# A change to a kernel

A Trainium2 kernel in Tile for eight cores. Each change is traced through the code before it is run; then its result is given, and at the end why.

## The inputs

From the reference program:

~~~python
D_MODEL = 2048
BATCH = 1
SEQ = 512
DEPTH = 1
PLE_DIM = 256
SG_HEADS = 4
SG_HEAD_DIM = 128
SG_WIDTH = SG_HEADS * SG_HEAD_DIM
SG_CHUNK = 128
SC_GROUPS = 4
SC_GROUP_DIM = 128
SC_WIDTH = SC_GROUPS * SC_GROUP_DIM
SC_KERNEL = 3
GDN_HEADS = 8
GDN_HEAD_DIM = 128
GDN_WIDTH = GDN_HEADS * GDN_HEAD_DIM
GDN_CONV = 4
GDN_CHUNK = 64
MIX_WIDTH = SG_WIDTH + SC_WIDTH + GDN_WIDTH
D_FF = 4 * D_MODEL
EPS = 1e-6
IN_SIZES = (2 * SG_WIDTH, 3 * SC_WIDTH, 3 * GDN_WIDTH, GDN_WIDTH, GDN_HEADS, GDN_HEADS)
IN_COLS = int(sum(IN_SIZES))
IN_SPLITS = [int(s) for s in np.cumsum(IN_SIZES)[:-1]]
kernel_name = "hybrid_sgu_shortconv_gdn_block"
_first_inputs = setup_float32
_narrow_inputs = setup_float32
~~~

The reference program's inputs, by name, type and shape, before any split over the cores:

~~~text
x: bfloat16 [1, 512, 2048]
p: bfloat16 [1, 1, 512, 256]
norm_mix: bfloat16 [1, 2048]
w_in: bfloat16 [1, 2048, 6672]
sg_ln_g: bfloat16 [1, 512]
sg_ln_b: bfloat16 [1, 512]
sg_w: bfloat16 [1, 4, 128, 128]
sg_b: bfloat16 [1, 4, 128]
sc_conv: bfloat16 [1, 3, 512]
gdn_conv: bfloat16 [1, 4, 3072]
gdn_a_log: bfloat16 [1, 8]
gdn_dt_bias: bfloat16 [1, 8]
gdn_norm: bfloat16 [1, 128]
out_norm_a: bfloat16 [1, 512]
out_norm_b: bfloat16 [1, 512]
w_o: bfloat16 [1, 2048, 2048]
norm_ffn: bfloat16 [1, 2048]
w_ff1: bfloat16 [1, 2048, 8192]
w_ff2: bfloat16 [1, 8192, 2048]
norm_ple: bfloat16 [1, 2048]
w_ple_gate: bfloat16 [1, 2048, 2048]
w_ple_proj: bfloat16 [1, 256, 2048]
norm_final: bfloat16 [2048]
~~~

## The kernel

This version passes the check below. Parts that the changes do not touch are left out, as marked.

~~~python
import math
from collections import deque
import numpy as np
import ml_dtypes
from concourse import mybir, bass
BF = mybir.dt.bfloat16
F32 = mybir.dt.float32
OP = mybir.AluOpType
AF = mybir.ActivationFunctionType
G8 = [list(range(8))]
ALL = ("core_a", "core_b", "hbm")
PAIR = ("core_a", "core_b")
EPS = 1e-6
def input_shard_spec():
    return {
        "sg_ln_g": (None, PAIR),
        "sg_ln_b": (None, PAIR),
        "sg_w": (None, PAIR, None, None),
        "sg_b": (None, PAIR, None),
        "sc_conv": (None, None, PAIR),
        "gdn_a_log": (None, ALL),
        "gdn_dt_bias": (None, ALL),
# ... lines 23 to 29 left out
R_SC, R_GN, R_OA, R_OB, R_SB, R_NF, R_PLE, R_B = 0, 3, 4, 5, 6, 7, 9, 25
def constants():
    i = np.arange(128)
    I, J = i[:, None], i[None, :]
    c = {}
    c["ident"] = (I == J).astype(np.float32)
    c["ident2"] = c["ident"]
    for s in range(7):
        c["m%d" % s] = ((I >> (s + 1) == J >> (s + 1)) & ((I >> s) & 1 == 1) & ((J >> s) & 1 == 0)).astype(np.float32)
    c["tril"] = (J <= I).astype(np.float32)
    c["triu"] = (I <= J).astype(np.float32)
    c["pair"] = (I % 32 == J % 32).astype(np.float32)
    c["up"] = np.where(J > I, 1e30, 0).astype(np.float32)
    names = list(c)
    return names, np.stack([c[n] for n in names], 1).astype(ml_dtypes.bfloat16)
def kernel(tc, ins, outs):
    nc = tc.nc
    out = outs[0]
    PE, DV, AC, PO, SP = nc.tensor, nc.vector, nc.scalar, nc.gpsimd, nc.sync
    pid = SP.partition_id()
    pidv = DV.partition_id()
    pidp = PO.partition_id()
    pida = AC.partition_id()
    with tc.sbuf_pool(name="big", bufs=1) as big, tc.sbuf_pool(name="sb", bufs=1) as sb, tc.psum_pool(name="ps", bufs=1) as pp:
        BANKS = {"A": (0, 2), "B": (2, 4), "C": (6, 2)}
        def bank(name, tag, dt=F32):
            first, n = BANKS[tag]
            return pp.tile([128, 512 if dt == F32 else 1024], dt, name=name, tag=tag, bufs=n, offset=first * 2048)
        def one_bank(name, i):
            return pp.tile([128, 512], F32, name=name, offset=i * 2048)
        def st(shape, dt, name, **kw):
            return sb.tile(shape, dt, name=name, **kw)
        def at(off, shape, name, dt=BF, **kw):
            return big.tile(shape, dt, name=name, offset=off, **kw)
        def after(waiter, earlier):
            tc.add_manual_dep(waiter.ins, earlier.ins.name, mybir.DependencyInfo(mybir.DependencyClass.Sync, mybir.DependencyReason.DATA), reason="paced load")
        onesb = st([128, 128], BF, "onesb")
        DV.memset(onesb[:], 1.0)
        onec = st([128, 1], F32, "onec")
# ... lines 69 to 78 left out
        def keep_busy(n):
            for _ in range(n):
                PE.matmul(dumb[:], lhsT=dum[:, 0:128], rhs=dum[:], start=True, stop=True)
        with tc.manual_schedule(engines={mybir.EngineType.PE, mybir.EngineType.Activation, mybir.EngineType.DVE, mybir.EngineType.Pool}):
            keep_busy(10)
            cn, cb = constants()
            cbd = nc.inline_tensor(cb, "cbd")
# ... lines 86 to 94 left out
            C = {n: cbt[:, j - 2, :] for j, n in enumerate(cn) if j >= 2}
# ... lines 96 to 98 left out
            def wload(off, col, n, name, dyn):
                t = at(off, [128, 16, n], name)
                SP.dma_start(out=t[:], in_=wbig[:, :, bass.ds(col + dyn * n, n)])
                return t
            w_ab = st([128, 16, 16], BF, "w_ab")
            SP.dma_start(out=w_ab[:], in_=wbig[:, :, 6656:6672])
            wk = at(32896, [128, 16, 128], "wk")
            for hf in range(2):
                SP.dma_start(out=wk[:, hf * 8:hf * 8 + 8, :], in_=wbig[:, hf * 8:hf * 8 + 8, bass.ds(3584 + pid * 128, 128)])
            SP.dma_start(out=cbt[:], in_=cbd[:, 2:, :])
            SP.dma_start(out=prmG[:], in_=ins["gdn_conv"][0].rearrange("j (s h c) -> j s h c", s=3, h=8)[:, :, bass.ds(pid, 1), :].rearrange("j s o c -> j s (o c)"))
            wv = wload(32896 + 8192, 4608, 128, "wv", pid)
            wq = wload(32896 + 4096, 2560, 128, "wq", pid)
            hp = pid // 2
            wz = wload(32896 + 12288, 5632, 128, "wz", pid)
            wsg = at(49280, [128, 16, 2, 128], "wsg")
            for j in range(2):
                SP.dma_start(out=wsg[:, :, j, :], in_=wbig[:, :, bass.ds(512 * j + hp * 128, 128)])
            wsc = at(65792, [128, 16, 3, 128], "wsc")
            for j in (1, 2, 0):
# ... lines 119 to 124 left out
            def load_ff1(i):
                return SP.dma_start(out=wf1[i][:], in_=ins["w_ff1"][0].rearrange("(k p) c -> p k c", p=128)[:, :, i * 256:(i + 1) * 256])
# ... lines 127 to 150 left out
            def rsq(o, i):
                PO.tensor_tensor(out=o, in0=i, in1=mhalf[:, 0:o.shape[-1]], op=OP.pow)
            def param_cols(prm, n, name, tag="A"):
                b = bank(name + "b", tag, BF)
                PE.transpose(b[:, 0:n], prm[:], ident[0:n, 0:n])
                t = st([128, n], F32, name)
                DV.tensor_copy(out=t[:], in_=b[:, 0:n])
                return t
# ... lines 159 to 163 left out
            for i in range(4):
# ... lines 165 to 172 left out
                for j in (0, 1, 3, 2):
                    for t in range(4):
                        PE.matmul(ssb[:, t:t + 1], lhsT=sqx[:, 4 * i + j, t * 128:(t + 1) * 128], rhs=onesb[:, 0:1], start=False, stop=(i == 3 and j == 2 and t == 3))
                keep_busy(4 if i < 3 else 1)
            ab = bank("ab", "C")
            def ab_mm(i):
                for k in range(16):
                    PE.matmul(ab[:, i * 16:i * 16 + 16], lhsT=xnT[:, k, 2 + i * 128:2 + i * 128 + 128], rhs=w_ab[:, k, :], start=(k == 0), stop=(k == 15))
            for i in range(4):
                ab_mm(i)
            sst = st([128, 4], F32, "sst")
            DV.tensor_scalar(out=sst[:], in0=ssb[:, 0:4], scalar1=1.0 / 2048, scalar2=EPS, op0=OP.mult, op1=OP.add)
            rx = st([128, 4], F32, "rx")
            rsq(rx[:], sst[:])
            sgw_raw = st([128, 128], BF, "sgw_raw")
            PO.dma_start(out=sgw_raw[:], in_=ins["sg_w"][0, 0])
# ... lines 189 to 196 left out
            th_ = (pidp % 2) * 256
            def xh_copy(q):
                AC.copy(out=xh[:, q * 4:q * 4 + 4, :], in_=xnT[:, q * 4:q * 4 + 4, bass.ds(tha, 258)])
            xh_copy(0)
            xh_copy(1)
            def rows_diag(r, n):
                dd = at(147712, [128, 4, 128], "rsd", tag="rsd", bufs=2)
                for c in range(n):
                    DV.tensor_scalar(out=dd[:, c, :], in0=ident, scalar1=r[:, c:c + 1], scalar2=None, op0=OP.mult)
                return dd
            def rows_mm(dd, n, name, tag):
                w = bank(name + "rw", tag)
                for c in range(n):
                    PE.matmul(w[:, c * 128:(c + 1) * 128], lhsT=onesb[:], rhs=dd[:, c, :], start=True, stop=True)
                return w
            def sum_cols(sq, n, name, tag):
                b = bank(name + "ss", tag)
                for c in range(n):
                    PE.matmul(b[:, c:c + 1], lhsT=sq[:, c * 128:(c + 1) * 128], rhs=onesb[:, 0:1], start=True, stop=True)
                return b[:, 0:n]
            dgc = st([128, 15, 128], BF, "dgc")
            rdx = rows_diag(rx, 4)
            abv = ab[:, 0:64].rearrange("p (i c) -> p i c", c=16)
            av = st([128, 4], F32, "av")
            bv = st([128, 4], F32, "bv")
            DV.tensor_tensor(out=av[:].unsqueeze(2), in0=abv[:, :, bass.ds(pidv, 1)], in1=rx[:].unsqueeze(2), op=OP.mult)
            DV.tensor_scalar(out=av[:], in0=av[:], scalar1=dtb[:, 0:1], scalar2=None, op0=OP.add)
            na = st([128, 4], F32, "na")
            DV.scalar_tensor_tensor(out=na[:], in0=av[:], scalar=-1.0, in1=av[:], op0=OP.mult, op1=OP.min)
            DV.tensor_tensor(out=bv[:].unsqueeze(2), in0=abv[:, :, bass.ds(pidv + 8, 1)], in1=rx[:].unsqueeze(2), op=OP.mult)
            ea = st([128, 4], F32, "ea")
            AC.activation(out=ea[:], in_=na[:], func=AF.Exp)
            la = st([128, 4], F32, "la")
            AC.activation(out=la[:], in_=ea[:], func=AF.Ln, bias=onec[:])
            spv = st([128, 4], F32, "spv")
            DV.scalar_tensor_tensor(out=spv[:], in0=av[:], scalar=0.0, in1=la[:], op0=OP.max, op1=OP.add)
            gv = st([128, 4], F32, "gv")
            DV.tensor_scalar(out=gv[:], in0=spv[:], scalar1=eal[:], scalar2=-1.0, op0=OP.mult, op1=OP.mult)
            todo = deque()
            owed = [0.0]
            def fill(us):
                owed[0] += us
                while todo and owed[0] > 0:
                    cost, f = todo.popleft()
                    owed[0] -= cost
                    f()
                if not todo:
                    owed[0] = 0.0
            def need(key):
                while key not in V:
                    fill(0.01 - owed[0])
            def later(cost, f):
                todo.append((cost, f))
            V = {}
            def mm_job(name, n_mm, cost, mm, tag="A"):
                def step(i):
                    def f():
                        if i == 0:
                            V[name] = bank(name, tag)
                        mm(V[name], i)
                    return f
                return [(cost, step(i)) for i in range(n_mm)]
            def proj_job(w, name):
                return mm_job(name, 16, 0.263, lambda b, k: PE.matmul(b[:], lhsT=w[:, k, :], rhs=xnT[:, k, 2:514], start=(k == 0), stop=(k == 15)))
            def silu2(y, name):
                th = at(143616, [128, 512], "th", tag="th", bufs=2)
                AC.activation(out=th[:], in_=y, func=AF.Tanh, scale=0.5)
                o = st([128, 512], BF, name)
                DV.scalar_tensor_tensor(out=o[:], in0=th[:], scalar=1.0, in1=y, op0=OP.add, op1=OP.mult)
                return o
            def pre_(name):
                pre = st([128, 515], BF, "pre", tag="pre", bufs=2)
                DV.memset(pre[:, 0:3], 0.0)
                DV.tensor_tensor(out=pre[:, 3:515], in0=V[name + "p"][:], in1=rrow[:, 2:514], op=OP.mult)
                V[name + "pre"] = pre
            def cv_(s, name):
                pre = V[name + "pre"]
                cv = bank(name + "cv", "A")
                for j in range(4):
                    PE.matmul(cv[:], lhsT=dgc[:, 4 * s + j, :], rhs=pre[:, j:j + 512], start=(j == 0), stop=(j == 3))
                V[name + "2"] = silu2(cv[:], name + "2")
            def sq_(name):
                sq = at(145664, [128, 512], "sq", tag="sq", bufs=2)
                AC.activation(out=sq[:], in_=V[name + "2"][:], func=AF.Square)
                V[name + "sq"] = sq
            def tok(src, name, tag):
                b = bank(name, tag, BF)
                for c in range(4):
                    PE.transpose(b[:, c * 128:(c + 1) * 128], src[:, c * 128:(c + 1) * 128], ident)
                return b[:, 0:512].rearrange("p (c d) -> p c d", c=4)
            def bc(col):
                return col.unsqueeze(2).broadcast_to([128, 4, 128])
            CH = [slice(c * 128, (c + 1) * 128) for c in range(4)]
# ... lines 290 to 299 left out
            def vt_():
                vt = tok(V["v2"], "vt", "C")
                DV.tensor_tensor(out=vk[:, :, 0:128], in0=vt, in1=bc(V["hbr"][:]), op=OP.mult)
                V["vt"] = vt
            def q_ss():
                b = sum_cols(V["qsq"][:], 4, "q", "C")
                bq = st([128, 4], F32, "bq")
                DV.tensor_scalar(out=bq[:], in0=b, scalar1=4 * EPS, scalar2=128 * EPS, op0=OP.add, op1=OP.mult)
                V["bq"] = bq
            def own():
                rh = st([128, 258], BF, "rh")
                PO.tensor_copy(out=rh[:], in_=rrow[:, bass.ds(th_, 258)])
                rh2 = st([128, 258], BF, "rh2")
                PO.tensor_tensor(out=rh2[:], in0=rh[:], in1=rh[:], op=OP.mult)
                rxh = st([128, 2], F32, "rxh")
                PO.tensor_copy(out=rxh[:], in_=rx[:, bass.ds((pidp % 2) * 2, 2)])
                V.update(rh=rh, rh2=rh2, rxh=rxh)
            def uv_mm(b, i):
                n, k = i // 16, i % 16
                PE.matmul(b[:, n * 256:(n + 1) * 256], lhsT=xh[:, k, 2 + n * 128:2 + n * 128 + 128], rhs=wsg[:, k, :, :].rearrange("p a b -> p (a b)"), start=(k == 0), stop=(k == 15))
            def qk_():
                qn = V["q2"]
                qe = at(134400, [128, 512], "qe")
# ... lines 323 to 335 left out
            ujob = mm_job("uv", 32, 0.132, uv_mm)
            def params_b():
                V["pcB"] = param_cols(prmB, R_B, "pcB", "C")
                for j in range(3):
                    PO.tensor_scalar(out=dgc[:, 12 + j, :], in0=ident, scalar1=V["pcB"][:, R_SC + j:R_SC + j + 1], scalar2=None, op0=OP.mult)
                sgm = st([128, 128], BF, "sgm")
                PO.tensor_tensor(out=sgm[:], in0=sgw_raw[:], in1=C["tril"], op=OP.mult)
                V["sgm"] = sgm
            def z_():
                zs = st([128, 512], BF, "zs")
                DV.tensor_tensor(out=zs[:], in0=V["zb"][:], in1=rrow[:, 2:514], op=OP.mult)
                z2 = silu2(zs[:], "z2")
                zg = at(137472, [128, 512], "zg")
                DV.tensor_scalar(out=zg[:], in0=z2[:], scalar1=V["pcB"][:, R_GN:R_GN + 1], scalar2=0.5, op0=OP.mult, op1=OP.mult)
                V["zg"] = zg
            def sgw_t():
                b = bank("sgwT", "C", BF)
                PE.transpose(b[:, 0:128], V["sgm"][:], ident)
                sgwT = st([128, 128], BF, "sgwT")
                AC.copy(out=sgwT[:], in_=b[:, 0:128])
                V["sgwT"] = sgwT
# ... lines 357 to 367 left out
            ysc = st([128, 256], BF, "ysc")
            def g_a():
                uv = V["uv"]
                for n in range(2):
# ... lines 372 to 384 left out
            def g_c():
                for n in range(2):
                    DV.tensor_scalar(out=vh[:, n, :], in0=g2[:, n, 1, :], scalar1=mv[:, n, 0:1], scalar2=rl[:, n:n + 1], op0=OP.subtract, op1=OP.mult)
                for j, op in ((0, OP.mult), (1, OP.add)):
                    DV.tensor_tensor(out=vh[:], in0=vh[:], in1=lnb[:, j, :].unsqueeze(1).broadcast_to([128, 2, 128]), op=op)
            def g_d():
                fb = bank("fb", "C")
                for n in range(2):
                    PE.matmul(fb[:, n * 128:(n + 1) * 128], lhsT=V["sgwT"][:], rhs=vh[:, n, :], start=True, stop=True)
                ssa = st([128, 2], F32, "ssa")
                for n in range(2):
                    DV.scalar_tensor_tensor(out=ya[:, n, :], in0=fb[:, n * 128:(n + 1) * 128], scalar=V["pcB"][:, R_SB:R_SB + 1], in1=g2[:, n, 0, :], op0=OP.add, op1=OP.mult)
                    AC.activation(out=st([128, 512], BF, "jk", tag="jk")[:, 0:128], in_=ya[:, n, :], func=AF.Square, accum_out=ssa[:, n:n + 1])
                V["ssa"] = ssa
            def g_e():
                DV.tensor_scalar(out=ra[:], in0=V["ssa"][:], scalar1=1.0 / 128, scalar2=4 * EPS, op0=OP.mult, op1=OP.add)
                rsq(ra[:], ra[:])
            def g_f():
                for n in range(2):
                    DV.tensor_scalar(out=da[:, n, :], in0=ident, scalar1=ra[:, n:n + 1], scalar2=None, op0=OP.mult)
                b = bank("yaT", "C")
                for n in range(2):
                    PE.matmul(b[:, n * 128:(n + 1) * 128], lhsT=ya[:, n, :], rhs=da[:, n, :], start=True, stop=True)
                AC.activation(out=ysg[:], in_=b[:, 0:256], func=AF.Copy, scale=V["pcB"][:, R_OA:R_OA + 1])
                send(2, ysg)
            def sc_mm(j):
                lo, n = (2, 256) if j == 0 else (0, 258)
                return mm_job("scp%d" % j, 16, 0.134, lambda b, k: PE.matmul(b[:, 0:n], lhsT=wsc[:, k, j, :], rhs=xh[:, k, lo:258], start=(k == 0), stop=(k == 15)))
            def sc1_():
                gcs_ = st([128, 258], BF, "gcs")
                DV.tensor_tensor(out=gcs_[:], in0=V["scp1"][:, 0:258], in1=V["rh2"][:], op=OP.mult)
                V["gcs"] = gcs_
            def sc2_():
                gm = st([128, 258], BF, "gm")
                DV.tensor_tensor(out=gm[:], in0=V["scp2"][:, 0:258], in1=V["gcs"][:], op=OP.mult)
                V["gm"] = gm
            def sc0_():
                gbs = st([128, 256], BF, "gbs")
                DV.tensor_tensor(out=gbs[:], in0=V["scp0"][:, 0:256], in1=V["rh"][:, 2:258], op=OP.mult)
                V["gbs"] = gbs
# ... lines 425 to 434 left out
            s1, s2, s0 = sc_mm(1), sc_mm(2), sc_mm(0)
            def run(job, *marks):
                at_ = 0
                for n, cost, f in marks:
                    todo.extend(job[at_:n])
                    later(cost, f)
                    at_ = n
                todo.extend(job[at_:])
            run(zjob, (4, 0, lambda: pre_("q")), (12, 1.05, lambda: cv_(0, "q")))
            run(ujob, (2, 0.1, params_b), (4, 0, lambda: sq_("q")), (8, 0.1, q_ss), (10, 0.4, qk_), (16, 0, z_), (24, 0.1, sgw_t))
            run(s1, (3, 0, g_a))
            run(s2, (1, 0, sc1_), (5, 0, g_b))
            run(s0, (2, 0, sc2_), (9, 0, g_c))
            later(0.4, sccv_)
            def y_ss():
                b = sum_cols(V["ybq"][:], 2, "y", "C")
                v = st([128, 2], F32, "yv")
                DV.tensor_scalar(out=v[:], in0=b, scalar1=1.0 / 128, scalar2=EPS, op0=OP.mult, op1=OP.add)
                rsq(v[:], v[:])
                V["ydd"] = rows_diag(v, 2)
            def y_out():
                w = rows_mm(V["ydd"], 2, "y", "C")
                DV.scalar_tensor_tensor(out=ysc[:], in0=V["yb"][:], scalar=V["pcB"][:, R_OB:R_OB + 1], in1=w[:, 0:256], op0=OP.mult, op1=OP.mult)
                send(3, ysc)
            kjob = proj_job(wk, "kp")
            for _, f in kjob[0:8]:
                f()
            xr = rows_mm(rdx, 4, "x", "C")
            AC.copy(out=rrow[:, 2:514], in_=xr[:])
            bt = st([128, 4], F32, "bt")
            AC.activation(out=bt[:], in_=bv[:], func=AF.Tanh, scale=0.5)
            xh_copy(2)
            xh_copy(3)
            b = bank("prmGb", "B", BF)
            for s_ in range(3):
                PE.transpose(b[:, s_ * 4:s_ * 4 + 4], prmG[:, s_, :], ident[0:4, 0:4])
            pcG = st([128, 12], F32, "pcG")
            DV.tensor_copy(out=pcG[:], in_=b[:, 0:12])
            for j in (4, 5, 6, 7):
                DV.tensor_scalar(out=dgc[:, j, :], in0=ident, scalar1=pcG[:, j:j + 1], scalar2=None, op0=OP.mult)
            triu = at(158976, [128, 128], "triu", F32)
            DV.tensor_copy(out=triu[:], in_=C["triu"])
            for j in (8, 9, 10, 11, 0, 1, 2, 3):
                PO.tensor_scalar(out=dgc[:, j, :], in0=ident, scalar1=pcG[:, j:j + 1], scalar2=None, op0=OP.mult)
            for _, f in kjob[8:16]:
                f()
            gsm = bank("gsm", "C")
            PE.matmul(gsm[:, 0:4], lhsT=triu[:], rhs=gv[:], start=True, stop=True)
            PE.matmul(gsm[:, 4:8], lhsT=ones32[:], rhs=gv[:], start=True, stop=True)
            grow = bank("grow", "C")
            for c in range(4):
                PE.matmul(grow[:, CH[c]], lhsT=gv[:, c:c + 1].broadcast_to([128, 128]), rhs=triu[:], start=True, stop=True)
            pre_("k")
            gcol = st([128, 8], F32, "gcol")
            DV.tensor_copy(out=gcol[:], in_=gsm[:, 0:8])
            d1 = at(151808, [128, 4, 128], "d1", F32)
            dec1 = at(130304, [128, 4, 128], "dec1")
            for c in range(4):
                DV.scalar_tensor_tensor(out=d1[:, c, :], in0=grow[:, CH[c]], scalar=gcol[:, c:c + 1], in1=C["up"], op0=OP.subtract, op1=OP.add)
            own()
            cv_(1, "k")
            AC.activation(out=dec1[:], in_=d1[:], func=AF.Exp, scale=-1.0)
            sq_("k")
            k2_ = V["k2"]
            beta = st([128, 4], F32, "beta")
            DV.tensor_scalar(out=beta[:], in0=bt[:], scalar1=0.5, scalar2=0.5, op0=OP.mult, op1=OP.add)
# ... lines 501 to 514 left out
            UT = [None, None]
            def mask(e, s):
                e.tensor_tensor(out=nM[s][:], in0=negA[:], in1=C["m%d" % s].unsqueeze(1).broadcast_to([128, 4, 128]), op=OP.mult)
# ... lines 518 to 536 left out
            def scal_a():
                DV.tensor_tensor(out=gd[:], in0=gcol[:, 4:8], in1=gcol[:, 0:4], op=OP.subtract)
                AC.activation(out=egc[:, 0:8], in_=gcol[:], func=AF.Exp)
                AC.activation(out=egc[:, 8:12], in_=gd[:], func=AF.Exp)
                AC.activation(out=erow[:], in_=grow[:], func=AF.Exp)
            def scal_b():
                DV.tensor_tensor(out=bex[:], in0=beta[:], in1=egc[:, 0:4], op=OP.mult)
                DV.tensor_tensor(out=bex[:], in0=bex[:], in1=kr2[:], op=OP.mult)
                DV.scalar_tensor_tensor(out=hbr[:], in0=beta[:], scalar=0.5, in1=kr[:], op0=OP.mult, op1=OP.mult)
                V["hbr"] = hbr
            def kt_():
                kt = at(146688, [128, 4, 128], "kts")
                AC.copy(out=kt[:], in_=tok(k2_, "kt", "C"))
                V["kt"] = kt
            def kbe_():
                PO.tensor_tensor(out=vk[:, :, 128:256], in0=V["kt"][:], in1=bc(bex[:]), op=OP.mult)
            def ktail_():
                PO.tensor_tensor(out=ktail[:], in0=V["kt"][:], in1=bc(egc[:, 8:12]), op=OP.mult)
            extra = deque([scal_a, scal_b, kt_, kbe_, ktail_])
            Ws = [None, None]
            def half(name, i):
                return pp.tile([128, 512], F32, name=name, tag="inv%d" % i, bufs=1, offset=(2 + i) * 2048)
            def w_part(s, g):
                w = half("w%d%d" % (s, g), g)
                for c in range(2):
                    PE.matmul(w[:, CH[c]], lhsT=nM[s][:, 2 * g + c, :], rhs=ident if s == 0 else UT[g][:, 0, CH[c]], start=True, stop=True)
                if s:
                    Ws[g] = st([128, 256], BF, "W", tag="W%d" % g, bufs=2)
                DV.tensor_tensor(out=Ws[g][:] if s else UT[g][:, 0, :], in0=w[:, 0:256], in1=ident2, op=OP.add)
# ... lines 566 to 580 left out
            def send(j, src):
                xc.remote_dma_broadcast_einops(yA[j][:], src[:], remote_sem=xc.sems[j], repeat="R p f -> S p R f")
                xc.wait_inc(xc.sems[j], 16, acquire=[yA[j][:]])
# ... lines 584 to 597 left out
            U = [UT[c // 2][:, 0, (c % 2) * 128:(c % 2) * 128 + 128] for c in range(4)]
# ... lines 599 to 612 left out
            S = [None] * 4
# ... lines 614 to 617 left out
            def s_first(c):
                sb_[c] = bank("sb%d" % c, "B")
                PE.matmul(sb_[c][:, 0:128], lhsT=ktail[:, c, :], rhs=sol[:, c, 0:128], start=True, stop=(c == 0))
# ... lines 621 to 629 left out
            def v_part(c):
                vb = bank("vn%d" % c, "B")
                PE.matmul(vb[:, 0:128], lhsT=nkcdT[:, CH[c]], rhs=S[c][:], start=True, stop=True)
                DV.tensor_tensor(out=vnew[:, c, :], in0=vb[:, 0:128], in1=sol[:, c, 0:128], op=OP.add)
            def mn_part(c):
                b = bank("mn%d" % c, "B")
                PE.matmul(b[:, 0:128], lhsT=sol[:, c, 128:256], rhs=ktail[:, c, :], start=True, stop=True)
                AC.activation(out=mn[:, CH[c]], in_=b[:, 0:128], func=AF.Copy, scale=-1.0)
            def s_next(c):
                S[c + 1] = st([128, 128], BF, "S%d" % c)
                if c:
                    PE.matmul(sb_[c][:, 0:128], lhsT=mn[:, CH[c]], rhs=S[c][:], start=False, stop=True)
                    DV.scalar_tensor_tensor(out=S[c + 1][:], in0=S[c][:], scalar=egc[:, 4 + c:5 + c], in1=sb_[c][:, 0:128], op0=OP.mult, op1=OP.add)
                else:
                    DV.tensor_copy(out=S[1][:], in_=sb_[0][:, 0:128])
            yc = [None, None]
            def o_norm_a(h):
                osq = st([128, 256], BF, "osq", tag="osq", bufs=2)
                AC.activation(out=osq[:], in_=ob[h][:, 0:256], func=AF.Square)
                V["osq%d" % h] = osq
                og = at(138496 + 512 * h, [128, 256], "og%d" % h)
                DV.tensor_tensor(out=og[:], in0=ob[h][:, 0:256], in1=V["zg"][:, h * 256:h * 256 + 256], op=OP.mult)
                V["og%d" % h] = og
            def o_norm_b(h):
                b = sum_cols(V["osq%d" % h][:], 2, "o%d" % h, "B")
                v = st([128, 2], F32, "ov", tag="ov", bufs=2)
                DV.scalar_tensor_tensor(out=v[:], in0=b, scalar=1.0 / 128, in1=V["bq"][:, 2 * h:2 * h + 2], op0=OP.mult, op1=OP.add)
                rsq(v[:], v[:])
                V["odd%d" % h] = rows_diag(v, 2)
            def o_norm_c(h):
                w = rows_mm(V["odd%d" % h], 2, "o%d" % h, "B")
                yc[h] = st([128, 256], BF, "yc%d" % h)
                DV.tensor_tensor(out=yc[h][:], in0=w[:, 0:256], in1=V["og%d" % h][:], op=OP.mult)
            F = 0.8
# ... lines 664 to 703 left out
            CT = [slice(0, 128), slice(128, 256)]
            def wo_part(j, ct, last):
                if j < 2:
                    for k in range(8):
                        PE.matmul(h2[ct][:, j * 256:j * 256 + 256], lhsT=wo[:, 8 + k, CT[ct]], rhs=yA[j][:, k, :], start=False, stop=(last and k == 7))
                else:
                    for k in range(4):
                        PE.matmul(h2[ct][:], lhsT=wo[:, 4 * (j - 2) + k, CT[ct]], rhs=yA[j][:, 2 * k:2 * k + 2, :], start=False, stop=(last and k == 3))
            def wo_both(j):
                for ct in range(2):
                    wo_part(j, ct, False)
            for ct in range(2):
                PE.matmul(h2[ct][:], lhsT=rrow[:, 0:1].broadcast_to([128, 128]), rhs=wo[:, 0:2, :], start=True, stop=False)
                for i in range(4):
                    PE.matmul(h2[ct][:, CH[i]], lhsT=xown[:, i, CT[ct]], rhs=ident, start=False, stop=False)
            g_d()
            y_ss()
            g_e()
            wo_both(0)
            y_out()
            g_f()
            ex.__exit__(None, None, None)
            wo_both(1)
            wo_both(3)
            hA = [at(119040 + 8192 * c, [128, 8, 512], "hA%d" % c) for c in range(2)]
            hT = st([128, 16, 64], BF, "hT")
            with tc.collective(replica_groups=G8, shared_outs=[hA[0][:], hA[1][:], hT[:]], sems=3) as cc:
                for ct in range(2):
                    wo_part(2, ct, True)
                    AC.activation(out=hg[:, ct, :], in_=h2[ct][:], func=AF.Copy, scale=pcB[:, R_NF + ct:R_NF + ct + 1])
                    cc.remote_dma_broadcast_einops(hA[ct][:], hg[:, ct, :], remote_sem=cc.sems[ct], repeat="R p f -> S p R f")
                    DV.tensor_copy(out=hr[:, :, ct, :].rearrange("p s (h t) -> p h s t", h=2), in_=h2[ct][:].rearrange("p (h s t) -> p h s t", h=2, s=8))
                cc.remote_dma_broadcast_einops(hT[:].rearrange("p (r a) f -> p r a f", a=2), hr[:], remote_sem=cc.sems[2], rearrange="R p S a f -> S p R a f")
                for ct in range(2):
                    cc.wait_inc(cc.sems[ct], 16, acquire=[hA[ct][:]])
                cc.wait_inc(cc.sems[2], 16, acquire=[hT[:]])
            hid = at(135424, [128, 8, 512], "hid")
            def ff1_part(b, m, ct):
                first = None
                for r in range(8):
                    i_ = PE.matmul(b[:], lhsT=wf1[m // 2][:, 2 * r + ct, (m % 2) * 128:(m % 2) * 128 + 128], rhs=hA[ct][:, r, :], start=(ct == 0 and r == 0), stop=(ct == 1 and r == 7))
                    first = first or i_
                return first
            def ff1_end(b, m):
                r = st([128, 512], BF, "rl1", tag="rl1", bufs=2)
                AC.activation(out=r[:], in_=b[:], func=AF.Relu)
                DV.tensor_tensor(out=hid[:, m, :], in0=r[:], in1=r[:], op=OP.mult)
# ... lines 751 to 753 left out
            def load_gate(k):
                after(SP.dma_start(out=wg[k][:], in_=ins["w_ple_gate"][0, k * 128:(k + 1) * 128, :]), firsts[0])
            dumb2 = one_bank("dumb2", 6)
            for _ in range(6):
                PE.matmul(dumb2[:], lhsT=wo[:, 0, 0:128], rhs=wo[:, 0:2, :], start=True, stop=True)
            fb1 = [one_bank("f1_%d" % m, m + 2) for m in range(4)]
            firsts = [ff1_part(fb1[m], m, 0) for m in range(4)]
# ... lines 761 to 774 left out
            def f1_full(m):
                b = one_bank("f1_%d" % m, m - 4)
                ff1_part(b, m, 0)
                ff1_part(b, m, 1)
                ff1_end(b, m)
# ... lines 780 to 792 left out
            b = pp.tile([128, 1024], BF, name="ptp", offset=6 * 2048)
# ... lines 794 to 811 left out
            PIECES = [[(0, 8), (8, 8)], [(0, 6), (6, 6), (12, 2), (14, 2)]]
# ... lines 813 to 822 left out
            PO.tensor_copy(out=pair[:], in_=C["pair"])
            ss3 = [None, None]
            hs = [None, None]
            def ff2_tile(h, j):
                q = [i for i, (lo, n) in enumerate(PIECES[h]) if lo <= j < lo + n][0]
                lo, n = PIECES[h][q]
                b = pp.tile([128, 512], F32, name="f2", tag="f2", bufs=2, offset=0)
                for k in range(8):
                    PE.matmul(b[:, 0:256], lhsT=wf2[k][:, j * 128:(j + 1) * 128], rhs=hid[:, k, h * 256:h * 256 + 256], start=(k == 0), stop=(k == 7))
                AC.copy(out=snd[h][q][:, :, j - lo, :], in_=b[:, 0:256].rearrange("p (s t) -> p s t", s=8))
                if j == lo + n - 1:
                    sem = cc.sems[2 * h + q]
                    cc.remote_dma_broadcast_einops(rcv[h][q][:], snd[h][q][:], remote_sem=sem, rearrange="R p S a f -> S p R a f")
                    cc.wait_inc(sem, 16, acquire=[rcv[h][q][:]])
            def sum_piece(h, q):
                lo, n = PIECES[h][q]
                w = n * 32
                src = rcv[h][q][:].rearrange("p r a f -> p r (a f)")
                rb = r2[:, h * 32:h * 32 + 32].unsqueeze(1).broadcast_to([128, n, 32])
                ks, fs = slice(lo, lo + n), slice(h * 32, h * 32 + 32)
                last = h == 1 and q >= 2
                t = at(71936, [128, 8, 32], "h3t", F32, tag="h3t")
                if last:
                    b = pp.tile([128, 512], F32, name="f2s", tag="f2", bufs=2, offset=0)
                    for r in range(8):
                        PE.matmul(b[:, 0:w], lhsT=ident, rhs=src[:, r, :], start=(r == 0), stop=(r == 7))
                    sm = b[:, 0:w].rearrange("p (a f) -> p a f", a=n)
                else:
                    t1 = at(65792, [128, 4, 256], "t1", F32, tag="t1")
                    DV.tensor_tensor(out=t1[:, :, 0:w], in0=src[:, 0:4, :], in1=src[:, 4:8, :], op=OP.add)
                    t2 = at(69888, [128, 2, 256], "t2", F32, tag="t2")
                    DV.tensor_tensor(out=t2[:, :, 0:w], in0=t1[:, 0:2, 0:w], in1=t1[:, 2:4, 0:w], op=OP.add)
                    DV.tensor_tensor(out=t[:, 0:n, :].rearrange("p a f -> p (a f)"), in0=t2[:, 0, 0:w], in1=t2[:, 1, 0:w], op=OP.add)
                    sm = t[:, 0:n, :]
                DV.tensor_tensor(out=t[:, 0:n, :], in0=sm, in1=rb, op=OP.mult)
                DV.tensor_tensor(out=h3[:, ks, fs], in0=t[:, 0:n, :], in1=hT[:, ks, fs], op=OP.add)
                DV.tensor_tensor(out=h3g[:, ks, fs], in0=h3[:, ks, fs], in1=pcB[:, R_PLE + lo:R_PLE + lo + n].unsqueeze(2).broadcast_to([128, n, 32]), op=OP.mult)
                if q == 0:
                    hs[h] = at(72960, [128, 16, 32], "hs", tag="hs")
                    ss3[h] = one_bank("ss3_%d" % h, 2)
                (DV if last else PO).tensor_tensor(out=hs[h][:, ks, :], in0=h3[:, ks, fs], in1=h3[:, ks, fs], op=OP.mult)
            def gate_piece(h, q):
                lo, n = PIECES[h][q]
                fs = slice(h * 32, h * 32 + 32)
                for k in range(lo, lo + n):
                    for qq in range(4):
                        PE.matmul(gt[h][qq * 32:qq * 32 + 32, :], lhsT=h3g[:, k, fs], rhs=wg[k][:, qq * 512:(qq + 1) * 512], start=(k == 0), stop=(k == 15), tile_position=(0, qq * 32))
                for k in range(lo, lo + n):
                    for qq in range(4):
                        PE.matmul(ss3[h][qq * 32:qq * 32 + 32, 0:1], lhsT=hs[h][:, k, :], rhs=onesb[:, 0:1], start=(k == 0), stop=(k == 15), tile_position=(0, qq * 32))
                for k in range(lo, lo + n):
                    qq = k // 4
                    PE.matmul(ht[h][qq * 32:qq * 32 + 32, (k % 4) * 128:(k % 4) * 128 + 128], lhsT=h3[:, k, fs], rhs=ident, start=True, stop=True, tile_position=(0, qq * 32))
            E_ = {}
            def ep_a(h):
                v = st([128, 1], F32, "r3h%d" % h)
                DV.tensor_scalar(out=v[:], in0=ss3[h][:, 0:1], scalar1=4.0 / 2048, scalar2=4 * EPS, op0=OP.mult, op1=OP.add)
                rsq(v[:], v[:])
                E_["r3h"] = v
            def ep_b(h):
                tg = st([128, 512], BF, "tg", tag="tg", bufs=2)
                AC.activation(out=tg[:], in_=gt[h][:], func=AF.Tanh, scale=E_["r3h"][:])
                DV.scalar_tensor_tensor(out=tg[:], in0=tg[:], scalar=1.0, in1=pj[:, h, :], op0=OP.add, op1=OP.mult)
                DV.tensor_tensor(out=h4[h][:], in0=ht[h][:], in1=tg[:], op=OP.add)
            def ep_c(h):
                s4 = st([128, 1], F32, "s4_%d" % h)
                AC.activation(out=st([128, 512], BF, "jk", tag="jk")[:], in_=h4[h][:], func=AF.Square, accum_out=s4[:])
                E_["s4"] = s4
            def ep_d(h):
                b = one_bank("n4_%d" % h, 3)
                PE.matmul(b[:, 0:1], lhsT=pair[:], rhs=E_["s4"][:], start=True, stop=True)
                v = st([128, 1], F32, "r4_%d" % h)
                DV.tensor_scalar(out=v[:], in0=b[:, 0:1], scalar1=1.0 / 2048, scalar2=EPS, op0=OP.mult, op1=OP.add)
                rsq(v[:], v[:])
                E_["r4"] = v
            def ep_e(h):
                DV.scalar_tensor_tensor(out=fo[:, h, :], in0=h4[h][:], scalar=E_["r4"][:], in1=nfb[:], op0=OP.mult, op1=OP.mult)
                sem = cc.sems[6 if h == 0 else 0]
                cc.remote_dma_broadcast_einops(fA[h][:], fo[:, h, :], remote_sem=sem, repeat="R p f -> S p R f")
                cc.wait_inc(sem, 16, acquire=[fA[h][:]])
            def ep_f(h):
                ov = out[0, h * 256:(h + 1) * 256, :].rearrange("(r t) (q c) -> q t r c", r=8, q=4)
                for q in range(4):
                    (SP if q % 2 == 0 or h == 0 else AC).dma_start(out=ov[q], in_=fA[h][q * 32:q * 32 + 32, :, :])
            with tc.collective(replica_groups=G8, shared_outs=[r[:] for rr in rcv for r in rr] + [fA[0][:]], sems=7) as cc:
# ... lines 908 to 932 left out
                ff2_tile(1, 14)
                sum_piece(1, 1)
                ff2_tile(1, 15)
                sum_piece(1, 2)
                gate_piece(1, 1)
                sum_piece(1, 3)
                gate_piece(1, 2)
# ... lines 940 to 945 left out
                ep_c(1)
                ep_d(1)
                ep_e(1)
            ep_f(1)
~~~

## The check

Each version is built for the chip and then run in the instruction-level simulator with its race detector on. The run must end, and the outputs must be finite and agree with the reference within bounds. A version can fail by a data race, a semaphore race, a deadlock, NaN or inf, wrong values, a read of memory that it has not written, or a refusal by the build. The simulator fills memory that was never written with NaN and refuses most reads of bytes that still belong to an earlier tile. Tile gives a tile its slot at its first write; tiles of one tag take their slots in the order in which the code first writes them, while other ready work may be reordered; a deadlock over slots is found when the kernel is built.

## Change 1, to the kernel above

~~~diff
--- before.py
+++ after.py
@@ -34,12 +34,12 @@
     c = {}
     c["ident"] = (I == J).astype(np.float32)
     c["ident2"] = c["ident"]
+    c["triu"] = (I <= J).astype(np.float32)
+    c["up"] = np.where(J > I, 1e30, 0).astype(np.float32)
     for s in range(7):
         c["m%d" % s] = ((I >> (s + 1) == J >> (s + 1)) & ((I >> s) & 1 == 1) & ((J >> s) & 1 == 0)).astype(np.float32)
     c["tril"] = (J <= I).astype(np.float32)
-    c["triu"] = (I <= J).astype(np.float32)
     c["pair"] = (I % 32 == J % 32).astype(np.float32)
-    c["up"] = np.where(J > I, 1e30, 0).astype(np.float32)
     names = list(c)
     return names, np.stack([c[n] for n in names], 1).astype(ml_dtypes.bfloat16)
 def kernel(tc, ins, outs):
@@ -101,13 +101,14 @@
                 SP.dma_start(out=t[:], in_=wbig[:, :, bass.ds(col + dyn * n, n)])
                 return t
             w_ab = st([128, 16, 16], BF, "w_ab")
-            SP.dma_start(out=w_ab[:], in_=wbig[:, :, 6656:6672])
             wk = at(32896, [128, 16, 128], "wk")
             for hf in range(2):
                 SP.dma_start(out=wk[:, hf * 8:hf * 8 + 8, :], in_=wbig[:, hf * 8:hf * 8 + 8, bass.ds(3584 + pid * 128, 128)])
-            SP.dma_start(out=cbt[:], in_=cbd[:, 2:, :])
+            SP.dma_start(out=w_ab[:], in_=wbig[:, :, 6656:6672])
             SP.dma_start(out=prmG[:], in_=ins["gdn_conv"][0].rearrange("j (s h c) -> j s h c", s=3, h=8)[:, :, bass.ds(pid, 1), :].rearrange("j s o c -> j s (o c)"))
+            SP.dma_start(out=cbt[:, 0:2, :], in_=cbd[:, 2:4, :])
             wv = wload(32896 + 8192, 4608, 128, "wv", pid)
+            SP.dma_start(out=cbt[:, 2:, :], in_=cbd[:, 4:, :])
             wq = wload(32896 + 4096, 2560, 128, "wq", pid)
             hp = pid // 2
             wz = wload(32896 + 12288, 5632, 128, "wz", pid)
@@ -175,11 +176,10 @@
                         PE.matmul(ssb[:, t:t + 1], lhsT=sqx[:, 4 * i + j, t * 128:(t + 1) * 128], rhs=onesb[:, 0:1], start=False, stop=(i == 3 and j == 2 and t == 3))
                 keep_busy(4 if i < 3 else 1)
             ab = bank("ab", "C")
+            dgc = st([128, 15, 128], BF, "dgc")
             def ab_mm(i):
                 for k in range(16):
                     PE.matmul(ab[:, i * 16:i * 16 + 16], lhsT=xnT[:, k, 2 + i * 128:2 + i * 128 + 128], rhs=w_ab[:, k, :], start=(k == 0), stop=(k == 15))
-            for i in range(4):
-                ab_mm(i)
             sst = st([128, 4], F32, "sst")
             DV.tensor_scalar(out=sst[:], in0=ssb[:, 0:4], scalar1=1.0 / 2048, scalar2=EPS, op0=OP.mult, op1=OP.add)
             rx = st([128, 4], F32, "rx")
@@ -216,22 +216,6 @@
                 return b[:, 0:n]
             dgc = st([128, 15, 128], BF, "dgc")
             rdx = rows_diag(rx, 4)
-            abv = ab[:, 0:64].rearrange("p (i c) -> p i c", c=16)
-            av = st([128, 4], F32, "av")
-            bv = st([128, 4], F32, "bv")
-            DV.tensor_tensor(out=av[:].unsqueeze(2), in0=abv[:, :, bass.ds(pidv, 1)], in1=rx[:].unsqueeze(2), op=OP.mult)
-            DV.tensor_scalar(out=av[:], in0=av[:], scalar1=dtb[:, 0:1], scalar2=None, op0=OP.add)
-            na = st([128, 4], F32, "na")
-            DV.scalar_tensor_tensor(out=na[:], in0=av[:], scalar=-1.0, in1=av[:], op0=OP.mult, op1=OP.min)
-            DV.tensor_tensor(out=bv[:].unsqueeze(2), in0=abv[:, :, bass.ds(pidv + 8, 1)], in1=rx[:].unsqueeze(2), op=OP.mult)
-            ea = st([128, 4], F32, "ea")
-            AC.activation(out=ea[:], in_=na[:], func=AF.Exp)
-            la = st([128, 4], F32, "la")
-            AC.activation(out=la[:], in_=ea[:], func=AF.Ln, bias=onec[:])
-            spv = st([128, 4], F32, "spv")
-            DV.scalar_tensor_tensor(out=spv[:], in0=av[:], scalar=0.0, in1=la[:], op0=OP.max, op1=OP.add)
-            gv = st([128, 4], F32, "gv")
-            DV.tensor_scalar(out=gv[:], in0=spv[:], scalar1=eal[:], scalar2=-1.0, op0=OP.mult, op1=OP.mult)
             todo = deque()
             owed = [0.0]
             def fill(us):
@@ -440,9 +424,10 @@
                     later(cost, f)
                     at_ = n
                 todo.extend(job[at_:])
-            run(zjob, (4, 0, lambda: pre_("q")), (12, 1.05, lambda: cv_(0, "q")))
-            run(ujob, (2, 0.1, params_b), (4, 0, lambda: sq_("q")), (8, 0.1, q_ss), (10, 0.4, qk_), (16, 0, z_), (24, 0.1, sgw_t))
-            run(s1, (3, 0, g_a))
+            run(zjob[0:8], (4, 0, lambda: pre_("q")))
+            run(ujob, (4, 1.05, lambda: cv_(0, "q")), (8, 0.1, params_b), (12, 0, lambda: sq_("q")), (16, 0.1, q_ss), (20, 0.4, qk_), (26, 0.1, sgw_t))
+            run(zjob[8:16], (1, 0, g_a))
+            run(s1, (2, 0, z_))
             run(s2, (1, 0, sc1_), (5, 0, g_b))
             run(s0, (2, 0, sc2_), (9, 0, g_c))
             later(0.4, sccv_)
@@ -457,14 +442,10 @@
                 DV.scalar_tensor_tensor(out=ysc[:], in0=V["yb"][:], scalar=V["pcB"][:, R_OB:R_OB + 1], in1=w[:, 0:256], op0=OP.mult, op1=OP.mult)
                 send(3, ysc)
             kjob = proj_job(wk, "kp")
-            for _, f in kjob[0:8]:
+            for _, f in kjob:
                 f()
             xr = rows_mm(rdx, 4, "x", "C")
             AC.copy(out=rrow[:, 2:514], in_=xr[:])
-            bt = st([128, 4], F32, "bt")
-            AC.activation(out=bt[:], in_=bv[:], func=AF.Tanh, scale=0.5)
-            xh_copy(2)
-            xh_copy(3)
             b = bank("prmGb", "B", BF)
             for s_ in range(3):
                 PE.transpose(b[:, s_ * 4:s_ * 4 + 4], prmG[:, s_, :], ident[0:4, 0:4])
@@ -472,19 +453,42 @@
             DV.tensor_copy(out=pcG[:], in_=b[:, 0:12])
             for j in (4, 5, 6, 7):
                 DV.tensor_scalar(out=dgc[:, j, :], in0=ident, scalar1=pcG[:, j:j + 1], scalar2=None, op0=OP.mult)
+            for i in range(4):
+                ab_mm(i)
+            pre_("k")
+            for j in (8, 9, 10, 11, 0, 1, 2, 3):
+                PO.tensor_scalar(out=dgc[:, j, :], in0=ident, scalar1=pcG[:, j:j + 1], scalar2=None, op0=OP.mult)
+            abv = ab[:, 0:64].rearrange("p (i c) -> p i c", c=16)
+            av = st([128, 4], F32, "av")
+            bv = st([128, 4], F32, "bv")
+            DV.tensor_tensor(out=av[:].unsqueeze(2), in0=abv[:, :, bass.ds(pidv, 1)], in1=rx[:].unsqueeze(2), op=OP.mult)
+            DV.tensor_scalar(out=av[:], in0=av[:], scalar1=dtb[:, 0:1], scalar2=None, op0=OP.add)
+            na = st([128, 4], F32, "na")
+            DV.scalar_tensor_tensor(out=na[:], in0=av[:], scalar=-1.0, in1=av[:], op0=OP.mult, op1=OP.min)
+            DV.tensor_tensor(out=bv[:].unsqueeze(2), in0=abv[:, :, bass.ds(pidv + 8, 1)], in1=rx[:].unsqueeze(2), op=OP.mult)
+            ea = st([128, 4], F32, "ea")
+            AC.activation(out=ea[:], in_=na[:], func=AF.Exp)
+            la = st([128, 4], F32, "la")
+            AC.activation(out=la[:], in_=ea[:], func=AF.Ln, bias=onec[:])
+            spv = st([128, 4], F32, "spv")
+            DV.scalar_tensor_tensor(out=spv[:], in0=av[:], scalar=0.0, in1=la[:], op0=OP.max, op1=OP.add)
+            gv = st([128, 4], F32, "gv")
+            DV.tensor_scalar(out=gv[:], in0=spv[:], scalar1=eal[:], scalar2=-1.0, op0=OP.mult, op1=OP.mult)
+            bt = st([128, 4], F32, "bt")
+            AC.activation(out=bt[:], in_=bv[:], func=AF.Tanh, scale=0.5)
+            xh_copy(2)
+            xh_copy(3)
             triu = at(158976, [128, 128], "triu", F32)
             DV.tensor_copy(out=triu[:], in_=C["triu"])
-            for j in (8, 9, 10, 11, 0, 1, 2, 3):
-                PO.tensor_scalar(out=dgc[:, j, :], in0=ident, scalar1=pcG[:, j:j + 1], scalar2=None, op0=OP.mult)
-            for _, f in kjob[8:16]:
-                f()
+            cvk = bank("kcv", "A")
+            for j in range(4):
+                PE.matmul(cvk[:], lhsT=dgc[:, 4 + j, :], rhs=V["kpre"][:, j:j + 512], start=(j == 0), stop=(j == 3))
             gsm = bank("gsm", "C")
             PE.matmul(gsm[:, 0:4], lhsT=triu[:], rhs=gv[:], start=True, stop=True)
             PE.matmul(gsm[:, 4:8], lhsT=ones32[:], rhs=gv[:], start=True, stop=True)
             grow = bank("grow", "C")
             for c in range(4):
                 PE.matmul(grow[:, CH[c]], lhsT=gv[:, c:c + 1].broadcast_to([128, 128]), rhs=triu[:], start=True, stop=True)
-            pre_("k")
             gcol = st([128, 8], F32, "gcol")
             DV.tensor_copy(out=gcol[:], in_=gsm[:, 0:8])
             d1 = at(151808, [128, 4, 128], "d1", F32)
@@ -492,7 +496,7 @@
             for c in range(4):
                 DV.scalar_tensor_tensor(out=d1[:, c, :], in0=grow[:, CH[c]], scalar=gcol[:, c:c + 1], in1=C["up"], op0=OP.subtract, op1=OP.add)
             own()
-            cv_(1, "k")
+            V["k2"] = silu2(cvk[:], "k2")
             AC.activation(out=dec1[:], in_=d1[:], func=AF.Exp, scale=-1.0)
             sq_("k")
             k2_ = V["k2"]
@@ -709,26 +713,29 @@
                 else:
                     for k in range(4):
                         PE.matmul(h2[ct][:], lhsT=wo[:, 4 * (j - 2) + k, CT[ct]], rhs=yA[j][:, 2 * k:2 * k + 2, :], start=False, stop=(last and k == 3))
-            def wo_both(j):
-                for ct in range(2):
-                    wo_part(j, ct, False)
-            for ct in range(2):
+            def resid(ct):
                 PE.matmul(h2[ct][:], lhsT=rrow[:, 0:1].broadcast_to([128, 128]), rhs=wo[:, 0:2, :], start=True, stop=False)
                 for i in range(4):
                     PE.matmul(h2[ct][:, CH[i]], lhsT=xown[:, i, CT[ct]], rhs=ident, start=False, stop=False)
             g_d()
+            resid(0)
+            wo_part(0, 0, False)
             y_ss()
             g_e()
-            wo_both(0)
+            wo_part(1, 0, False)
+            resid(1)
             y_out()
             g_f()
             ex.__exit__(None, None, None)
-            wo_both(1)
-            wo_both(3)
+            wo_part(0, 1, False)
+            wo_part(3, 0, False)
             hA = [at(119040 + 8192 * c, [128, 8, 512], "hA%d" % c) for c in range(2)]
             hT = st([128, 16, 64], BF, "hT")
             with tc.collective(replica_groups=G8, shared_outs=[hA[0][:], hA[1][:], hT[:]], sems=3) as cc:
                 for ct in range(2):
+                    if ct:
+                        wo_part(1, 1, False)
+                        wo_part(3, 1, False)
                     wo_part(2, ct, True)
                     AC.activation(out=hg[:, ct, :], in_=h2[ct][:], func=AF.Copy, scale=pcB[:, R_NF + ct:R_NF + ct + 1])
                     cc.remote_dma_broadcast_einops(hA[ct][:], hg[:, ct, :], remote_sem=cc.sems[ct], repeat="R p f -> S p R f")
@@ -754,7 +761,7 @@
             def load_gate(k):
                 after(SP.dma_start(out=wg[k][:], in_=ins["w_ple_gate"][0, k * 128:(k + 1) * 128, :]), firsts[0])
             dumb2 = one_bank("dumb2", 6)
-            for _ in range(6):
+            for _ in range(11):
                 PE.matmul(dumb2[:], lhsT=wo[:, 0, 0:128], rhs=wo[:, 0:2, :], start=True, stop=True)
             fb1 = [one_bank("f1_%d" % m, m + 2) for m in range(4)]
             firsts = [ff1_part(fb1[m], m, 0) for m in range(4)]
@@ -856,47 +863,54 @@
                     sm = t[:, 0:n, :]
                 DV.tensor_tensor(out=t[:, 0:n, :], in0=sm, in1=rb, op=OP.mult)
                 DV.tensor_tensor(out=h3[:, ks, fs], in0=t[:, 0:n, :], in1=hT[:, ks, fs], op=OP.add)
-                DV.tensor_tensor(out=h3g[:, ks, fs], in0=h3[:, ks, fs], in1=pcB[:, R_PLE + lo:R_PLE + lo + n].unsqueeze(2).broadcast_to([128, n, 32]), op=OP.mult)
                 if q == 0:
                     hs[h] = at(72960, [128, 16, 32], "hs", tag="hs")
                     ss3[h] = one_bank("ss3_%d" % h, 2)
                 (DV if last else PO).tensor_tensor(out=hs[h][:, ks, :], in0=h3[:, ks, fs], in1=h3[:, ks, fs], op=OP.mult)
+                DV.tensor_tensor(out=h3g[:, ks, fs], in0=h3[:, ks, fs], in1=pcB[:, R_PLE + lo:R_PLE + lo + n].unsqueeze(2).broadcast_to([128, n, 32]), op=OP.mult)
             def gate_piece(h, q):
                 lo, n = PIECES[h][q]
                 fs = slice(h * 32, h * 32 + 32)
                 for k in range(lo, lo + n):
-                    for qq in range(4):
-                        PE.matmul(gt[h][qq * 32:qq * 32 + 32, :], lhsT=h3g[:, k, fs], rhs=wg[k][:, qq * 512:(qq + 1) * 512], start=(k == 0), stop=(k == 15), tile_position=(0, qq * 32))
+                    qq = k // 4
+                    PE.matmul(ht[h][qq * 32:qq * 32 + 32, (k % 4) * 128:(k % 4) * 128 + 128], lhsT=h3[:, k, fs], rhs=ident, start=True, stop=True, tile_position=(0, qq * 32))
                 for k in range(lo, lo + n):
                     for qq in range(4):
                         PE.matmul(ss3[h][qq * 32:qq * 32 + 32, 0:1], lhsT=hs[h][:, k, :], rhs=onesb[:, 0:1], start=(k == 0), stop=(k == 15), tile_position=(0, qq * 32))
                 for k in range(lo, lo + n):
-                    qq = k // 4
-                    PE.matmul(ht[h][qq * 32:qq * 32 + 32, (k % 4) * 128:(k % 4) * 128 + 128], lhsT=h3[:, k, fs], rhs=ident, start=True, stop=True, tile_position=(0, qq * 32))
+                    for qq in range(4):
+                        PE.matmul(gt[h][qq * 32:qq * 32 + 32, :], lhsT=h3g[:, k, fs], rhs=wg[k][:, qq * 512:(qq + 1) * 512], start=(k == 0), stop=(k == 15), tile_position=(0, qq * 32))
             E_ = {}
             def ep_a(h):
                 v = st([128, 1], F32, "r3h%d" % h)
                 DV.tensor_scalar(out=v[:], in0=ss3[h][:, 0:1], scalar1=4.0 / 2048, scalar2=4 * EPS, op0=OP.mult, op1=OP.add)
                 rsq(v[:], v[:])
                 E_["r3h"] = v
+            HC = [slice(0, 256), slice(256, 512)]
             def ep_b(h):
+                DV.tensor_tensor(out=h4[h][:], in0=ht[h][:], in1=pj[:, h, :], op=OP.add)
+                s4 = st([128, 2], F32, "s4_%d" % h)
                 tg = st([128, 512], BF, "tg", tag="tg", bufs=2)
-                AC.activation(out=tg[:], in_=gt[h][:], func=AF.Tanh, scale=E_["r3h"][:])
-                DV.scalar_tensor_tensor(out=tg[:], in0=tg[:], scalar=1.0, in1=pj[:, h, :], op0=OP.add, op1=OP.mult)
-                DV.tensor_tensor(out=h4[h][:], in0=ht[h][:], in1=tg[:], op=OP.add)
+                for c in HC:
+                    AC.activation(out=tg[:, c], in_=gt[h][:, c], func=AF.Tanh, scale=E_["r3h"][:])
+                for i, c in enumerate(HC):
+                    DV.tensor_tensor(out=tg[:, c], in0=tg[:, c], in1=pj[:, h, c], op=OP.mult)
+                    DV.tensor_tensor(out=h4[h][:, c], in0=h4[h][:, c], in1=tg[:, c], op=OP.add)
+                E_["s4"] = s4
             def ep_c(h):
-                s4 = st([128, 1], F32, "s4_%d" % h)
-                AC.activation(out=st([128, 512], BF, "jk", tag="jk")[:], in_=h4[h][:], func=AF.Square, accum_out=s4[:])
-                E_["s4"] = s4
+                for i, c in enumerate(HC):
+                    AC.activation(out=st([128, 512], BF, "jk", tag="jk")[:, c], in_=h4[h][:, c], func=AF.Square, accum_out=E_["s4"][:, i:i + 1])
             def ep_d(h):
                 b = one_bank("n4_%d" % h, 3)
-                PE.matmul(b[:, 0:1], lhsT=pair[:], rhs=E_["s4"][:], start=True, stop=True)
+                for i in range(2):
+                    PE.matmul(b[:, 0:1], lhsT=pair[:], rhs=E_["s4"][:, i:i + 1], start=(i == 0), stop=(i == 1))
                 v = st([128, 1], F32, "r4_%d" % h)
                 DV.tensor_scalar(out=v[:], in0=b[:, 0:1], scalar1=1.0 / 2048, scalar2=EPS, op0=OP.mult, op1=OP.add)
                 rsq(v[:], v[:])
                 E_["r4"] = v
             def ep_e(h):
                 DV.scalar_tensor_tensor(out=fo[:, h, :], in0=h4[h][:], scalar=E_["r4"][:], in1=nfb[:], op0=OP.mult, op1=OP.mult)
+            def ep_s(h):
                 sem = cc.sems[6 if h == 0 else 0]
                 cc.remote_dma_broadcast_einops(fA[h][:], fo[:, h, :], remote_sem=sem, repeat="R p f -> S p R f")
                 cc.wait_inc(sem, 16, acquire=[fA[h][:]])
@@ -933,6 +947,7 @@
                 ff2_tile(1, 14)
                 sum_piece(1, 1)
                 ff2_tile(1, 15)
+                ep_s(0)
                 sum_piece(1, 2)
                 gate_piece(1, 1)
                 sum_piece(1, 3)
@@ -946,4 +961,5 @@
                 ep_c(1)
                 ep_d(1)
                 ep_e(1)
+                ep_s(1)
             ep_f(1)
~~~

### Trace

1. The diff, in order.
 - `constants()`: `triu` and `up` move to positions 2 and 3.
 - SP loads: `w_ab` goes after `wk`; `cbt` is loaded in two parts, `0:2` and `2:`.
 - A second `dgc = st(...)` is added before `ab_mm`; the `ab_mm` calls and the `av`..`gv` block move below the `kp` job.
 - Filler queue: `zjob` is cut into `[0:8]` and `[8:16]`, with all 32 steps of `ujob` between them; `cv_(0, "q")` moves to `ujob` step 4, `g_a` into the second half of `zjob`, and `z_` into `s1`. This concerns tag "A", banks 0 and 1.
 - The `kp` job runs whole; the conv for k is issued as `cvk`; `xh_copy(2)` and `xh_copy(3)` move down.
 - `resid` and `wo_part` are reordered over `h2[0]` and `h2[1]`.
 - `dumb2` grows from 6 to 11 matmuls.
 - Tail: `h3g` after `hs`; gate matmuls last; `ep_b`, `ep_c`, `ep_d` work in halves with `s4` [128,2]; `ep_s` is split from `ep_e`.

2. Do the constants still match? The new names are ident, ident2, triu, up, m0..m6, tril, pair: 13. `C` uses `j - 2`, so triu is 0, up is 1, m0 is 2, pair is 10. `cbt[:, 0:2]` takes `cbd[:, 2:4]`, which is triu and up; `cbt[:, 2:]` takes `cbd[:, 4:]`, from m0 on. Every slice is written and the index agrees.

3. Does the doubled `dgc` collide? The first handle has no printed write before the second `dgc = st([128, 15, 128], BF, "dgc")` rebinds the name. A tile takes its slot at its first write, so the unused handle takes none. Lines 189 to 196 are left out and are not guessed at. All printed writes (`dgc[:, j, :]`, `dgc[:, 12 + j, :]`) come after the rebinding.

4. Does the moved `ab` break tag "C" (banks 6 and 7)? The first writes now run `xr`, `ab`, `gsm`, `grow`. `xr` is released by `AC.copy(out=rrow[:, 2:514], in_=xr[:])`; `ab` by the two DVE reads into `av` and `bv`. On PE, `gsm` comes after the conv and needs `gv` and `triu`. The DVE chain to `gv` needs ACT's `ea` and `la`, which follow the `rrow` copy on ACT. None of these waits for `gsm`, so no cycle is visible here. `pre_("k")` reads `V["kp"]` after all 16 steps and `rrow` after its copy. `cvk` has `dgc[:, 4..7]` from DVE before its matmuls, and `V["kpre"]` is set by `pre_("k")`.

5. Tag "A": who holds its two slots in the new filler order? `BANKS = {"A": (0, 2), ...}` gives first bank 0 and `bufs=2`. `proj_job` calls `mm_job` without a tag, so a projection's bank has tag "A". `ujob = mm_job("uv", 32, 0.132, uv_mm)` is also "A", and `cv_` writes `cv = bank(name + "cv", "A")`. The line that builds `zjob` is left out; its 16-step cut, the `wz` load shaped like `wk`, `wv`, `wq`, and `V["zb"]` in `z_` fit `proj_job(wz, "zb")`. The order before the change is worth running as a test of that reading.

6. The old order by hand. `zb` opens at `zjob` step 0 beside `qp`. `pre_("q")` after step 4 reads `qp` and frees its slot. `cv_(0, "q")` after step 12 takes that slot, and `silu2` frees it with its ACT and DVE reads. `uv` then opens in it. `z_` after `ujob` step 16 frees `zb`; `scp1` takes that slot; `g_a` in `s1` comes before `scp2` needs the slot of `uv`. At most two tiles are live at each point, which fits `zb` being in "A".

7. The new order by hand.
 - `run(zjob[0:8], (4, 0, lambda: pre_("q")))`: step 0 opens `zb` with `start=(k == 0)`. After step 4 `qp` is read and its slot is free. Steps 4 to 7 accumulate; the group is half done, with k = 8..15 still to come.
 - `run(ujob, (4, 1.05, lambda: cv_(0, "q")), ...)`: step 0 opens `uv`, in the slot that `qp` left. Steps 0 to 3 accumulate n = 0, k = 0..3. Both banks are now held.
 - After step 4, `cv_(0, "q")` asks for `qcv`, the third tile of a tag with two slots.

8. Can either holder be released before `qcv` is first written? `zb` has its remaining matmuls in `run(zjob[8:16], (1, 0, g_a))`, queued after all 32 `uv` steps, and its reader `z_` in `run(s1, (2, 0, z_))`. `uv` has 28 matmuls left and its reader `g_a` after one step of `zjob[8:16]`. All these matmuls come after the `qcv` matmuls on PE.

9. Could the scheduler put the later matmuls in front of `qcv`? The block is opened with `tc.manual_schedule(engines={mybir.EngineType.PE, ...})`, which lists PE, so its instructions keep the written order. The Trainium skill's TensorE page also says that MATMULs start and complete in program order and only LDWEIGHTS is pulled ahead. So `qcv` waits for a release of `zb` or `uv`, and both releases need matmuls that stand behind `qcv`. That is a cycle.

10. Could `fill` or `need` alter this? `todo` is a deque served by `popleft`; the costs decide how many entries run at a time, not their order. `need` also calls only `fill`. Work issued between fills can only add to the order; it cannot bring `zjob[8:16]` ahead. The cycle is independent of timing.

11. The remaining filler marks, briefly. `z_` uses `V["pcB"]`, set by `params_b` earlier in the same deque. `sq_("q")`, `q_ss` and `qk_` stay behind `cv_`. `g_a` follows all of `ujob`, so it reads a finished `uv`.

12. `h2` order. `resid(0)` starts bank `h2[0]` with `start=True` over 512 columns before `wo_part(0, 0, False)`; `resid(1)` precedes `wo_part(0, 1, False)`. Each ct then gets j = 0, 1 (ct 1), 3, 2; for ct 0 j = 1 comes before the exit. `last` is true only for j = 2, in both. Sums are complete. Whether `hA` shares bytes with `yA` is not printed.

13. Tail algebra. The old value is ht + (tanh + 1)·pj; the new one is (ht + pj) + tanh·pj, the same up to rounding. `s4` gets both columns from `accum_out` in `ep_c`, and `ep_d` adds them with `start=(i == 0)` and `stop=(i == 1)`. `tg`, `pj` and `h4` are DVE operands with one PSUM input, `ht`. `ep_s(0)` needs `fo` from `ep_e(0)`, whose call is in left-out lines. `ep_s(1)` follows `ep_e(1)` and uses `sems[0]` as before.

14. Weighing. One fault stands: three live tiles on the two slots of tag "A", `zb` (half accumulated), `uv` and `qcv`, with every release behind the blocked instruction on PE. It holds on every schedule and is met while the build assigns slots, before any value is computed. The one unseen link is the tag of `zb`, which the printed `proj_job` and the old order support. The forecast is a deadlock found at build time.

Verdict before the run: it deadlocks (chance of passing: 8 in 100).

### Result

The version deadlocked.

~~~text
concourse.bass_interp.DeadlockException: Deadlock detected!
Tile qcv_862 (needed by I-863, InstMatmult from kernel.py::260) is waiting for a slot of tag 'A' of pool 'ps' (bufs=2); all of that tag's slots are held by uv_857, zb_785.
If the tiles on a line above must be live at the same time, raise bufs= for their tag or give some of them another tag.
If tiles on the same bytes must be live at the same time, give one of them other bytes, for example with offset= or a larger ring window.
Core 0, ins I-864, InstMatmult from kernel.py::260 deadlocked waiting for instruction I-863, InstMatmult from kernel.py::260 to start in instruction I-864
Core 0, ins I-865, InstMatmult from kernel.py::260 deadlocked waiting for instruction I-864, InstMatmult from kernel.py::260 to start in instruction I-865
Core 0, ins I-868, InstActivation from kernel.py::247 deadlocked waiting for instruction I-866, InstMatmult from kernel.py::260 to complete in instruction I-868
Core 0, ins I-870, InstTensorScalarPtr from kernel.py::249 deadlocked waiting for instruction I-868, InstActivation from kernel.py::247 to complete in instruction I-870
Core 0, ins I-872, InstMatmult from kernel.py::645 deadlocked waiting for instruction I-866, InstMatmult from kernel.py::260 to start in instruction I-872
Core 0, ins I-873, InstTensorScalarPtr from kernel.py::646 deadlocked waiting for instruction I-872, InstMatmult from kernel.py::645 to complete in instruction I-873
Core 0, ins I-873, InstTensorScalarPtr from kernel.py::646 deadlocked waiting for instruction I-870, InstTensorScalarPtr from kernel.py::249 to start in instruction I-873
Core 0, ins I-875, InstMatmult from kernel.py::636 deadlocked waiting for instruction I-872, InstMatmult from kernel.py::645 to start in instruction I-875
Core 0, ins I-876, InstTensorTensor from kernel.py::637 deadlocked waiting for instruction I-875, InstMatmul
~~~

## Trying a fix

Step 7 of the trace found this fault: `qcv_862`, needed by matmul I-863, is the third tile of tag 'A', whose two slots are held by `uv_857` and `zb_785`. A repair has to write and read `qcv` before `uv` opens. Moving its mark to the end of `zjob[0:8]` keeps the split of `zjob`.

~~~diff
--- before.py
+++ after.py
@@ -425,6 +425,6 @@
                     at_ = n
                 todo.extend(job[at_:])
-            run(zjob[0:8], (4, 0, lambda: pre_("q")))
-            run(ujob, (4, 1.05, lambda: cv_(0, "q")), (8, 0.1, params_b), (12, 0, lambda: sq_("q")), (16, 0.1, q_ss), (20, 0.4, qk_), (26, 0.1, sgw_t))
+            run(zjob[0:8], (4, 0, lambda: pre_("q")), (8, 1.05, lambda: cv_(0, "q")))
+            run(ujob, (8, 0.1, params_b), (12, 0, lambda: sq_("q")), (16, 0.1, q_ss), (20, 0.4, qk_), (26, 0.1, sgw_t))
             run(zjob[8:16], (1, 0, g_a))
             run(s1, (2, 0, z_))
~~~

`qcv` takes the slot that `qp` left and `silu2` frees it before `uv` opens. `g_a` then frees `uv` for `scp1`, and `z_` frees `zb` for `scp2`, so tag "A" never needs a third slot. The patch adds no tile or bytes; it only moves where `fill` stops. The main risk is a hidden second fault: `yA[1]` and `yA[3]` are now read after the first send to `hA[0]`, and the offsets of `yA` are not printed. Chance of passing: 74 in 100.

The patched version passed the check.

The pass confirms that no circular slot wait remains and that the order of `yA` reads and `hA` sends passes; the patched version was not run on a chip. The patch cures the fault, giving up the four `uv` matmuls ahead of the q conv. "has to" is too strong: finishing and reading `zb` first would also free a slot. That `g_a` frees `uv` rests on lines of its body that are left out; the pass shows only that its slot comes free without a cycle. "only moves where `fill` stops" is false: `cv_(0, "q")` also moves ahead of those matmuls.

## Why change 1 failed

A third tile on two slots may wait only for a holder whose last matmul stands ahead of it on PE and whose last reader does not itself wait, through its engine's order or its data, for the third tile. That follows from `bufs=n` in `bank`, with PE listed in `tc.manual_schedule`. Before the change, `cv_(0, "q")` stood ahead of all of `ujob`, so the conv took the slot that `pre_("q")` had freed, and `uv` opened after `silu2` had read it.

On a chip. The build stops while the instructions are being ordered, so no program exists and nothing reaches a chip.

The trace in hindsight. The forecast was right. Steps 7 to 9 decided it. Steps 5 and 6 took the tag of `zb` from a likely reading, since the line building `zjob` is left out; the message, which lists `zb_785` among the holders of tag 'A', settles it. Step 12 leaves open whether `hA` shares bytes with `yA`, and step 13 where `ep_e(0)` is called. The pass of the patched version does not print either answer, but it shows that neither point breaks the check.

To carry over. When accumulation groups on one PSUM tag are split or reordered in an in-order filler queue, count the live tiles at each new first write against `bufs`, and, where all slots are held, check that at least one holder's last matmul is queued before it and that this holder's last reader, which may be written later on another engine, does not wait for anything behind it.
